# A change to a kernel

A Trainium2 kernel in raw Bass. Each change is traced through the code before it is run; then its result is given, and at the end why.

## The inputs

From the reference program:

~~~python
D_MODEL = 1024
BATCH = 1
SEQ = 512
DEPTH = 2
CHUNK = 64
N_META = 16
N_A_LAYERS = DEPTH // 2
N_B_LAYERS = DEPTH - N_A_LAYERS
D_RNN = 3 * D_MODEL // 2
N_LRU_BLOCKS = 16
LRU_BLOCK = D_RNN // N_LRU_BLOCKS
LRU_C = 8.0
CONV_A_WIDTH = 4
N_FOX_HEADS = 16
FOX_HEAD_DIM = D_MODEL // N_FOX_HEADS
Q_BLOCK = 128
D_FF = ((8 * D_MODEL // 3 + 255) // 256) * 256
CONV_F_WIDTH = 3
DN_ALPHA = (2 * DEPTH) ** 0.25
DN_BETA = (8 * DEPTH) ** -0.25
LN_EPS = 1e-5
SSD_D_INNER = D_MODEL
SSD_HEADDIM = 64
SSD_HEADS = SSD_D_INNER // SSD_HEADDIM
SSD_GROUPS = 2
SSD_STATE = 128
SSD_CONV = 5
SSD_CHUNK = 128
MLSTM_D = D_MODEL
MLSTM_HEADS = 8
MLSTM_HEADDIM = MLSTM_D // MLSTM_HEADS
MLSTM_CHUNK = 128
GLA_HEADS = 4
GLA_DK = D_MODEL // 2
GLA_DV = D_MODEL
GLA_HEAD_DK = GLA_DK // GLA_HEADS
GLA_HEAD_DV = GLA_DV // GLA_HEADS
GLA_RANK = 16
GLA_TAU = 16.0
GLA_CHUNK = 64
FFN_DIM = 11 * D_MODEL // 4
FFN_CONV = 3
NORM_EPS = 1e-6
SSD_XBC = SSD_D_INNER + 2 * SSD_GROUPS * SSD_STATE
def setup_inputs(seed=0):
    out = dict(first_inputs(seed))
    for name, value in second_inputs(seed + 1).items():
        if name != "x":
            out[name + "_2"] = value
    return out
def setup_inputs(seed=0):
    import zlib
    import numpy as np
    out = dict(_drawn_inputs(seed))
    spreads = {}
    factors = {'a_b_r': 25.186, 'a_b_i': 8.0, 'ab_ig_bias_2': 8.0}
    for name, (base, spread) in spreads.items():
        noise = np.random.default_rng([zlib.crc32(name.encode()), seed]).standard_normal(out[name].shape)
        drawn = base * np.exp(spread * noise) if base else spread * noise
        out[name] = jnp.asarray(drawn.astype(out[name].dtype))
    for name, factor in factors.items():
        out[name] = (out[name] * factor).astype(out[name].dtype)
    return out
~~~

## The kernel

This version passes the check below. Parts that the changes do not touch are left out, as marked.

~~~python
from contextlib import ExitStack
import concourse.bass as bass
from concourse import mybir
import numpy as np
F32 = mybir.dt.float32
ALU = mybir.AluOpType
ACT = mybir.ActivationFunctionType
AXX = mybir.AxisListType.X
ds = bass.ds
P = 128
D = 1024
KD = D // P
META = 16
SEQ = 512
T1 = META + SEQ
T2 = SEQ
# ... lines 17 to 20 left out
NF = DFF // P
SLOTS = 4
BUFS = 4
# ... lines 24 to 26 left out
UNITS = {}
# ... lines 28 to 33 left out
N_UNITS = _u
COLS = {}
# ... lines 36 to 66 left out
    def loop(self, i, per, begin=0):
        self.n -= begin * per
        self.start, self.per, self.begin = self.n, per, begin
        self.at = i * per
    def end(self, trips):
        assert self.n - self.start == self.per, ("per", self.n - self.start)
        self.n += (trips - 1 + self.begin) * self.per
        self.at = 0
def build(nc, x_t, units, cols, gate_w2, out):
    ctx = ExitStack()
    with ctx:
# ... lines 78 to 81 left out
        X = sb("residual", [P, KD, T1])
        Z = sb("stream", [P, KD, T1])
        A = sb("acts", [P, NF, T1])
        W = sb("w_ring", [P, SLOTS, KD, P])
        PAR = sb("params", [P, N_COLS])
        ID = sb("identity", [P, P])
        ONES = sb("ones", [P, P])
        MEANW = sb("mean_weights", [P, 3, P])
# ... lines 90 to 94 left out
        SMALL = sb("small", [P, 192])
        SCR = sb("scratch", [P, 20200])
        PS = ctx.enter_context(nc.psum_tensor("psum", [P, 8, 512], F32))
        PSF = PS[:, :, :].rearrange("p b c -> p (b c)")
        SQ_AT = 0
        def scratch(at, *shape):
            n = int(np.prod(shape))
            v = SCR[:, at:at + n]
            if len(shape) == 2:
                v = v.rearrange("p (a b) -> p a b", a=shape[0])
            if len(shape) == 3:
                v = v.rearrange("p (a b c) -> p a b c", a=shape[0], b=shape[1])
            return v
        def ps_tile(bank, T, rows=P):
# ... lines 109 to 113 left out
        def col(name, k=0, rows=P):
            if isinstance(k, int):
                return PAR[0:rows, COLS[name] + k:COLS[name] + k + 1]
            return PAR[0:rows, ds(k + COLS[name], 1)]
# ... lines 118 to 120 left out
        tile_free = sem("tile_free")
# ... lines 122 to 133 left out
        def S(name):
            if name not in sems:
                sems[name] = sem(name)
            return sems[name]
# ... lines 138 to 166 left out
        def product_done(i, b, p, q, before=0):
# ... lines 168 to 170 left out
        def copy_done(i, b, n, q, before=0):
            return i * 8 + (8 * (b + 1 - before) + 2 * (n - 1) + q + 1)
        def add_done(i, b, what, q, before=0):
# ... lines 174 to 198 left out
        TILES = {}
# ... lines 200 to 226 left out
                def tile(j):
                    buffer_free("fox", i, 4, j, 4)
                    s = unit(UNITS["fox"], i, 4, j)
                    if j == 2:
                        chunks = [(1, 0, 0, META)] + [(0, P * q, META + P * q, P) for q in range(4)]
                        gemm_tokens(bank(j), s, h, chunks).then_inc(tile_full, 1)
                    else:
                        gemm(bank(j), [(s, 0, KD)], h, T1).then_inc(tile_full, 1)
# ... lines 235 to 297 left out
        def fox_act(act, c, full):
# ... lines 299 to 306 left out
            with act.Fori(0, KD) as i:
# ... lines 308 to 321 left out
                def scaled(n):
# ... lines 323 to 327 left out
                    nc.scalar.activation(fx_o[0:qn, 64 * hh:64 * hh + 64], PS[0:qn, 2, 64 * hh:64 * hh + 64], ACT.Copy,
                                         scale=fx_rs[0:qn, n % 4:n % 4 + 1]).then_inc(S("fx_on"), 1)
                for n, (ch, hh) in enumerate(STEPS):
# ... lines 331 to 336 left out
                    nc.scalar.activation(fx_p[0:qn, n % 2, 0:ke], PSF[0:qn, base:base + ke], ACT.Exp, bias=fx_nm[0:qn, n % 2:n % 2 + 1],
                                         accum_out=fx_sum[0:qn, n % 2:n % 2 + 1]).then_inc(S("fx_exp"), 1)
# ... lines 339 to 396 left out
        NC4 = T2 // P
# ... lines 398 to 422 left out
        def quarters(ap):
            return ap.rearrange("p (j c) -> p j c", j=NC4)
# ... lines 425 to 434 left out
        def ssd_pe(pe, unit, buffer_free, gemm, gemm_tokens, h):
# ... lines 436 to 447 left out
            def tile(name, t):
                buffer_free(name, 0, 0, t, 2)
                s = unit(UNITS[name], 0, 0, t)
                gemm((TILES[name] + t) % 2, [(s, 0, KD)], h, T2).then_inc(tile_full, 1)
# ... lines 452 to 465 left out
            for d, upto in ((0, LOWER), (1, UPPER)):
                half = slice(32 * d, 32 * d + 32)
# ... lines 468 to 473 left out
            for d, rest in ((0, AFTER), (1, PRIOR)):
                half = slice(32 * d, 32 * d + 32)
# ... lines 476 to 556 left out
            def within(hd):
# ... lines 558 to 573 left out
                half = slice(64 * hh, 64 * hh + 64)
# ... lines 575 to 595 left out
        def ssd_act(act, c, full):
# ... lines 597 to 605 left out
            def silu(q):
                act.wait_ge(S("sd_conv"), q + 1)
                if q < 4:
                    dst = sd_b[:, q, :] if q < 2 else sd_c[:, q - 2, :]
# ... lines 610 to 654 left out
            for hd in range(16):
# ... lines 656 to 658 left out
                for d in range(2):
                    for j in range(NC4):
                        at = T2 * d + P * j
                        fall = a.activation(sd_e[:, hd % 2, at:at + P], PS[:, 2 + 2 * (hd % 2) + d, P * j:P * j + P], ACT.Relu,
                                            bias=mx_cs[:, j, 32 * d + hd:32 * d + hd + 1], scale=-1.0)
# ... lines 664 to 678 left out
        def conv_rest(dve, c, b, w0, signal):
            w = lambda k: PAR[:, w0 + k:w0 + k + 1]
            for k in range(1, 5):
                ins = nc.vector.scalar_tensor_tensor(out=sd_y[:, b, :], in0=sd_xp[:, b, k:k + T2], scalar=w(k), in1=sd_y[:, b, :],
# ... lines 683 to 686 left out
        def ssd_dve(dve, c, log1p_of_exp):
# ... lines 688 to 702 left out
            for d in range(2):
                cols_ = slice(32 * d, 32 * d + 16)
                ins = v.scalar_tensor_tensor(out=la[:, :, cols_], in0=dt_cols[:, :, cols_], scalar=-1.0, in1=over(mx_nega[:, 16 * d:16 * d + 16], 16),
                                             op0=ALU.mult, op1=ALU.mult)
            ins.then_inc(S("mx_la"), 1)
            for q in range(12):
                dve.wait_ge(S("sd_tap"), q + 1)
                conv_rest(dve, c, q % 2, COLS["ab_conv"] + 6 * (8 + q if q < 4 else q - 4), "sd_conv")
                if q == 4:
# ... lines 712 to 714 left out
                    for d in range(2):
                        ins = v.tensor_tensor(g_cols[:, :, 32 * d:32 * d + 8], x[:, :, 32 * d + 24:32 * d + 32], mx_cs[:, :, 32 * d + 16:32 * d + 24],
                                              ALU.subtract)
                    ins.then_inc(S("mx_g"), 1)
                if q == 6:
                    for g in range(2):
                        dve.wait_ge(S("sd_cbp"), g + 1)
                        for d, keep in ((0, LOWER), (1, UPPER)):
                            v.tensor_tensor(quarters(sd_cbm[:, g, d, :]), quarters(PS[:, 2 + g, :]), over(keep[:, :], P), ALU.mult).then_inc(S("sd_cbm"), 1)
# ... lines 724 to 730 left out
            for d in range(2):
                own = slice(32 * d, 32 * d + 8)
                ins = v.tensor_tensor(fl_cols[:, :, own], quarters(PS[:, 5, 0:256])[:, :, own], mx_cs[:, :, 32 * d + 16:32 * d + 24], ALU.add)
            ins.then_inc(S("mx_fm"), 1)
# ... lines 735 to 742 left out
            def state(n):
# ... lines 744 to 754 left out
                v.tensor_tensor(now, now, psum, ALU.add).then_inc(S("sd_h"), 1)
# ... lines 756 to 769 left out
            def with_dt(p):
# ... lines 771 to 775 left out
                for d in range(2):
                    at = 32 * d + 2 * p
                    ins = v.tensor_tensor(four(sd_xdt[p % 2][:, d, :, :]), four(sd_xt[:, :, P * p:P * p + P]),
                                          dt_cols[:, :, at:at + 2].rearrange("p j (h o) -> p j h o", o=1).to_broadcast([P, NC4, 2, 64]), ALU.mult)
                ins.then_inc(S("sd_xdt"), 1)
# ... lines 781 to 784 left out
            def output(p):
# ... lines 786 to 788 left out
                dve.wait_ge(tile_free, BUFS + TILES["ssd"] + 8 + p + 1)
                v.tensor_tensor(y, y, A[:, 8 + p, 0:T2], ALU.mult).then_inc(S("sd_out"), 1)
# ... lines 791 to 799 left out
        def ssd_norm(dve, c):
            v = nc.vector
            for g in range(2):
                dve.wait_ge(S("sd_std"), g + 1)
                c(v.reciprocal(sd_rms[:, g, :], sd_rms[:, g, :]))
                for k in range(4 * g, 4 * g + 4):
                    v.scalar_tensor_tensor(out=A[:, k, 0:T2], in0=A[:, k, 0:T2], scalar=col("ssd_norm", k), in1=sd_rms[:, g, :],
                                           op0=ALU.mult, op1=ALU.mult).then_inc(S("sd_norm"), 1)
        def ssd_pool(pool, c):
            g_ = nc.gpsimd
            c(g_.tensor_tensor(sd_sel[0:48, :], ID[0:48, 0:16], ID[0:48, 32:48], ALU.add))
            g_.tensor_tensor(AFTER, UPPER[:, :], ID[:, :], ALU.subtract)
            g_.tensor_tensor(PRIOR, LOWER[:, :], ID[:, :], ALU.subtract)
            g_.tensor_copy(SD_PICK, sd_sel[0:48, :].rearrange("p (h o) -> p h o", o=1).to_broadcast([48, 16, P])).then_inc(S("sd_consts"), 1)
# ... lines 814 to 817 left out
        def mlstm_tile(pe, unit, buffer_free, gemm, gemm_tokens, h, i, j):
            buffer_free("mlstm", i, 4, j, 2)
            s = unit(UNITS["mlstm"], i, 4, j)
            bank = (TILES["mlstm"] + j) % 2
# ... lines 822 to 825 left out
        def mlstm_pe(pe, unit, buffer_free, gemm, gemm_tokens, h):
            tile = lambda i, j: mlstm_tile(pe, unit, buffer_free, gemm, gemm_tokens, h, i, j)
            def head(i, more):
# ... lines 829 to 835 left out
                pe.wait_ge(tile_free, i * 4 + (BUFS + TILES["mlstm"] + 2))
# ... lines 837 to 848 left out
                pe.wait_ge(tile_free, i * 4 + (BUFS + TILES["mlstm"] + 4))
# ... lines 850 to 861 left out
                for t in range(NC4):
                    mm = nc.tensor.transpose(PS[:, 2, P * t:P * t + P], ml_h[:, t, :], ID[:, :])
                mm.then_inc(S("ml_ot"), 1)
            with pe.Fori(0, 7) as i:
# ... lines 866 to 869 left out
        def mlstm_act(act, c, full):
            a = nc.scalar
            act.wait_ge(S("ml_ones"), 1)
            with act.Fori(0, 8) as i:
                bank = lambda j: (TILES["mlstm"] + j) % 2
                full("mlstm", i, 4, 0)
                a.activation(ml_q, PS[:, bank(0), :], ACT.Copy).then_inc(tile_free, 1)
                full("mlstm", i, 4, 1)
                a.activation(ml_k, PS[:, bank(1), :], ACT.Copy, scale=float(P) ** -0.5).then_inc(tile_free, 1)
                for q in range(8):
# ... lines 880 to 882 left out
                    a.activation(ml_d[:, d, j, lo:hi], ml_d[:, d, j, lo:hi], ACT.Exp).then_inc(S("ml_exp"), 1)
                full("mlstm", i, 4, 2)
                a.activation(ml_v[:, :, 0:P], PS[:, bank(2), :].rearrange("p (j c) -> p j c", j=4), ACT.Copy).then_inc(tile_free, 1)
                full("mlstm", i, 4, 3)
                a.activation(ml_o, PS[:, bank(3), :].rearrange("p (j c) -> p j c", j=4), ACT.Sigmoid).then_inc(tile_free, 1)
                for t in range(NC4):
                    act.wait_ge(S("ml_h"), i * 4 + (t + 1))
                    a.activation(ml_sq, ml_h[:, t, :], ACT.Square, accum_out=ml_ss[:, t:t + 1]).then_inc(S("ml_sum"), 1)
                    act.wait_ge(S("ml_sum"), i * 4 + (t + 1))
                a.activation(ml_ss, ml_ss, ACT.Sqrt, bias=SMALL[:, 181:182], scale=1.0 / P).then_inc(S("ml_std"), 1)
                act.wait_ge(S("ml_ot"), i + 1)
                a.activation(A[:, i + 8, 0:T2], PS[:, 2, :], ACT.Copy, scale=col("mlstm_norm", i)).then_inc(S("ml_out"), 1)
        def mlstm_dve(dve, c):
            v = nc.vector
            v.memset(ml_v[:, :, P:P + 1], 1.0).then_inc(S("ml_ones"), 1)
            def head(i, first):
                for q in range(8):
# ... lines 900 to 903 left out
                    v.tensor_scalar(ml_d[:, d, j, lo:hi], PS[:, 2 + d, lo:hi], g_cols[:, j, ds(i + 32 * d, 1)], 0.0,
                                    ALU.add, ALU.min).then_inc(S("ml_arg"), 1)
# ... lines 906 to 913 left out
                for t in range(NC4):
# ... lines 915 to 918 left out
                    for d in range(2):
                        c(v.scalar_tensor_tensor(out=ml_ad[:, d:d + 1], in0=ml_nd[:, d:d + 1], scalar=fl_cols[:, t, ds(i + 32 * d, 1)],
                                                 in1=den[d], op0=ALU.max, op1=ALU.max))
                    c(v.reciprocal(ml_ad, ml_ad))
                    c(v.tensor_scalar(ml_h[:, t, :], PS[:, bank, 0:P], ml_ad[:, 0:1], None, ALU.mult))
                    c(v.scalar_tensor_tensor(out=ml_h[:, t, :], in0=PS[:, bank, 256:256 + P], scalar=ml_ad[:, 1:2], in1=ml_h[:, t, :],
                                             op0=ALU.mult, op1=ALU.add))
                    v.tensor_tensor(ml_h[:, t, :], ml_h[:, t, :], ml_o[:, t, :], ALU.mult).then_inc(S("ml_h"), 1)
                dve.wait_ge(S("ml_std"), i + 1)
                c(v.reciprocal(ml_ss, ml_ss))
                for t in range(NC4):
                    ins = v.tensor_scalar(ml_h[:, t, :], ml_h[:, t, :], ml_ss[:, t:t + 1], None, ALU.mult)
                    if t < NC4 - 1:
                        c(ins)
                ins.then_inc(S("ml_hn"), 1)
            head(0, True)
            with dve.Fori(1, 8) as i:
                c.loop(i, 4 * (1 + 2 + 1 + 2) + 1 + 3, begin=1)
                head(i, False)
            c.end(7)
        def mlstm_pool(pool, c):
            pool.wait_ge(S("sd_out"), 8)
            with pool.Fori(0, 8) as i:
                pool.wait_ge(S("ml_bcast"), i + 1)
                nc.gpsimd.tensor_tensor(ml_m[0:40, :], ML_NEG_M[0:40, :], sd_sel[0:40, ds(i, 1)].to_broadcast([40, T2]), ALU.mult).then_inc(S("ml_rm"), 1)
                for q in range(8):
                    j, d = divmod(q, 2)
                    pool.wait_ge(S("ml_exp"), i * 8 + (q + 1))
                    own = ml_d[:, d, j, P * j:P * j + P]
                    nc.gpsimd.tensor_tensor(own, own, (LOWER, UPPER)[d][:, :], ALU.mult).then_inc(S("ml_mask"), 1)
# ... lines 949 to 959 stand in the diff
        GSTEPS = [[(0, q, q + 1) for q in range(NG - 1)], [(1, q, q - 1) for q in range(NG - 1, 0, -1)]]
        GSTEPS = [s for pair in zip(*GSTEPS) for s in pair]
        NST = len(GSTEPS)
        def gl_rows(ch):
            return slice(GC * (ch % 2), GC * (ch % 2) + GC)
        def gla_pe(pe, unit, buffer_free, gemm, gemm_tokens, h):
            pe.wait_ge(tile_free, BUFS + TILES["gla_pre"])
            s = unit(UNITS["gla_pre"], 0, 0, 0)
            gemm(TILES["gla_pre"] % 2, [(s, 0, KD)], h, T2, 0, 48, ready=lambda k: when("glain", "x", k + 1)).then_inc(tile_full, 1)
            def tile(t):
# ... lines 970 to 989 stand in the diff
                    for j in range(NC4):
                        mm = nc.tensor.transpose(PS[:, 4 + d, P * j:P * j + P], gl_ke[:, d, P * j:P * j + P], ID[:, :])
                    mm.then_inc(S("gl_kp"), 1)
                for d in range(2):
                    for ch in range(NG):
# ... lines 995 to 1075 stand in the diff
            for d, at in ((0, 0), (1, GC - 1)):
                c(v.memset(gl_reset[:, d, :].rearrange("p (a b) -> p a b", b=GC)[:, :, at:at + 1], 0.0))
            for d, keep in ((0, LOWER), (1, UPPER)):
# ... lines 1079 to 1129 stand in the diff
            for q in range(4):
                sp.dma_start(X[:, 2 * q:2 * q + 2, :], x_t[:, 2 * q:2 * q + 2, :]).then_inc(x_loaded[q], 16)
            sp.dma_start(PAR[:, :], cols).then_inc(loaded, 16)
            for b in range(1, SLOTS):
                sp.dma_start(W[:, b, :, :], units[b]).then_inc(w_full[b], 16)
            sp.dma_start(gl_w2[:, :], gate_w2).then_inc(w2_loaded, 16)
            for n in range(SLOTS, N_UNITS):
                sp.wait_ge(*slot_left(n - SLOTS))
                sp.dma_start(W[:, n % SLOTS, :, :], units[n]).then_inc(w_full[n % SLOTS], 16)
            sp.wait_ge(*when("ffn3", "x", KD))
            sp.dma_start(out, X[:, :, META:T1]).then_inc(out_done, 16)
            sp.wait_ge(out_done, 16)
        @block.tensor
        def _(pe):
            def unit(base, i, per, j):
                u = base + j
                slot = u % SLOTS
                if isinstance(i, int):
                    pe.wait_ge(w_full[slot], 16 * ((u + i * per) // SLOTS + 1))
                else:
                    pe.wait_ge(w_full[slot], i * (16 * (per // SLOTS)) + 16 * (u // SLOTS + 1))
                return slot
            def buffer_free(name, i, per, j, bufs):
                pe.wait_ge(tile_free, i * per + (TILES[name] + j + 1 + BUFS - bufs))
            def gemm(bank, slots, rhs, T, m0=0, m1=P, last=True, ready=None):
                for slot, first, count in slots:
                    s = slot if isinstance(slot, int) else slot()
                    for b, t, n in parts(T):
# ... lines 1158 to 1166 left out
            def gemm_tokens(bank, slot, h, chunks):
                for b, c, t, rows in chunks:
                    for k in range(KD):
                        mm = nc.tensor.matmul(PS[0:rows, bank + b, c:c + P], h(k)[:, t:t + rows], W[:, slot, k, :],
                                              start=(k == 0), stop=(k == KD - 1))
                        if k == 0 and (b, c, t, rows) == chunks[-1]:
# ... lines 1173 to 1180 left out
            def quads(i, b, u0, h, T, chunk, src, ready=None):
                H = T // 2
                for p, q in PRODUCTS:
# ... lines 1184 to 1216 left out
                    for k in range(h):
                        if ready and q == 0 and p in (1, 2):
                            pe.wait_ge(*ready(k + (h if p == 2 else 0)))
                        mm = nc.tensor.matmul(out, weights(k), moving(k), start=(p in (1, 2, 5) and k == 0), stop=(k == h - 1),
                                              skip_group_check=(p != 2))
                    mm.then_inc(q_product, 1)
            def down(name, u0, b, chunk, T):
                for c, count in enumerate(KS[name]):
                    with pe.Fori(0, 2) as i:
                        quads(i, b + 2 * c, u0 + KD * c, count // 2, T, chunk + c, lambda k, t, e, c=c: A[:, KD * c + k, t:e])
            def projection(name, T):
                pe.wait_ge(tile_free, BUFS + TILES[name])
                down(name, UNITS[name], BODIES[name], CHUNKS[name], T)
            def norm(name, T, centred, summed=False):
                if centred:
                    pe.wait_ge(tile_free, BUFS + {"lru": TILES["ffn0"], "ffn0": TILES["fox_f"], "fox": TILES["ffn1"], "ffn1": TILES["ssd_pre"]}[name])
                    pe.wait_ge(*when(name, "zsum", KD - 1))
                    for b, t, n in parts(T):
                        mm = nc.tensor.matmul(PS[:, b, 0:n], MEANW[:, 0, :], NORM_MU[:, t:t + n], start=True, stop=True)
                    mm.then_inc(shared("mean", name), 1)
                if summed:
                    pe.wait_ge(tile_free, BUFS + {"mix": TILES["ffn2"], "ffn2": TILES["gla_pre"], "gla": TILES["ffn3"], "ffn3": TILES["end"]}[name])
                    pe.wait_ge(*when(name, "sqsum", KD - 1))
                    nc.tensor.matmul(PS[:, 2, 0:T], MEANW[:, 0, :], NORM_MU[:, 0:T], start=True, stop=True).then_inc(shared("var", name), 1)
                    return
                for k in range(KD):
                    pe.wait_ge(*when(name, "sq", k + 1))
                    for b, t, n in parts(T):
                        mm = nc.tensor.matmul(PS[:, 2 + b, 0:n], MEANW[:, 0, :], A[:, k, t:t + n], start=(k == 0), stop=(k == KD - 1))
                mm.then_inc(shared("var", name), 1)
            def ffn(n, T, h, before):
                name = f"ffn{n}"
                normed = lambda k: when(before, "x", k + 1)
                pe.wait_ge(tile_free, BUFS + TILES[name])
                with pe.Fori(0, NF // 2) as i:
# ... lines 1252 to 1257 left out
            with pe.Fori(0, 4) as i:
# ... lines 1259 to 1310 left out
        def _(act):
            c = Chain(act, s_act)
            credit(act, "ml_out")
            act.sem_inc(tile_free, BUFS)
            act.sem_inc(q_copied, 8)
            def full(name, i, per, j):
                act.wait_ge(tile_full, i * per + (TILES[name] + j + 1))
            def copies(i, b, T):
                H = T // 2
                for n, p, what in ((1, 1, "11"), (2, 6, "12"), (3, 7, "22")):
                    for q in range(2):
                        act.wait_ge(q_product, product_done(i, b, p, q))
                        act.wait_ge(q_added, add_done(i, b, what, q, before=1))
                        nc.scalar.activation(kept(q, n, H), quad_bank(q, p, H), ACT.Copy).then_inc(q_copied, 1)
            def down(name, b, T):
                H = T // 2
                for c in range(len(KS[name])):
                    with act.Fori(0, 2) as i:
                        copies(i, b + 2 * c, T)
                        for q in range(2):
                            act.wait_ge(q_product, product_done(i, b + 2 * c, 4, q))
                            act.wait_ge(q_added, add_done(i, b + 2 * c, "12", q, before=1))
                            nc.scalar.activation(kept(q, 4, H), quad_bank(q, 4, H), ACT.Copy).then_inc(q_copied, 1)
# ... lines 1334 to 1336 left out
            def squares(name, T):
                if T == T2:
                    norm_of = {"mix_out": "mix", "gla_out": "gla"}.get(name, name)
                    for k in range(KD):
                        act.wait_ge(q_added, z_ready(norm_of, k))
                        nc.scalar.activation(scratch(SQ_AT, KD, T2)[:, k, :], Z[:, k, 0:T2], ACT.Square).then_inc(shared("sq", norm_of), 1)
            def norm(name, T, src, centred, ready, ready_n, eps):
                if centred:
                    act.wait_ge(*when(name, "mean", 1))
                    nc.scalar.activation(sv(NORM_MU[:, 0:T], T), ps_tile(0, T), ACT.Copy).then_inc(shared("mu", name), 1)
                spare = 96 + NORMS.index(name)
                nc.scalar.activation(SMALL[:, spare:spare + 1], SMALL[:, eps:eps + 1], ACT.Sqrt)
                for k in range(KD if ready else 0):
                    act.wait_ge(ready, ready_n(k))
                    nc.scalar.activation(A[:, k, 0:T], src(k), ACT.Square).then_inc(shared("sq", name), 1)
                act.wait_ge(*when(name, "var", 1))
                nc.scalar.activation(sv(NORM_R[:, 0:T], T), ps_tile(2, T), ACT.Sqrt, bias=SMALL[:, eps:eps + 1]).then_inc(shared("std", name), 1)
                if centred:
                    for k in range(KD):
                        act.wait_ge(*when(name, "sc", k + 1))
                        nc.scalar.activation(X[:, k, :], Z[:, k, :], ACT.Identity, bias=bias_col(name, k)).then_inc(shared("x", name), 1)
            def bias_col(name, k):
                return {"lru": col("ln1_b", k), "ffn0": col("ln2_b", k), "fox": col("ln1_b", 8 + k), "ffn1": col("ln2_b", 8 + k)}[name]
            def ffn(n, T):
# ... lines 1361 to 1363 left out
                par = COLS[name]
                nc.scalar.activation(SMALL[:, 110 + n:111 + n], SMALL[:, 182:183], ACT.Gelu_apprx_tanh)
                act.wait_ge(*when(name, "pad", 1))
                with act.Fori(0, NF // 2) as i:
                    copies(i, b, T)
                    def tap(j):
                        w0 = 16 * i + (par + 8 * (j // 2) + 4 * (j % 2))
                        nc.scalar.activation(y[:, j, 0:T], xp[:, j, 0:T], ACT.Identity, bias=PAR[:, ds(w0 + 3, 1)],
                                             scale=PAR[:, ds(w0, 1)]).then_inc(shared("tap", name), 1)
# ... lines 1373 to 1393 left out
            with act.Fori(0, 4) as i:
                c.loop(i, 3)
                act.wait_ge(S("lru_act"), i * 3 + 1)
                for j in range(3):
# ... lines 1398 to 1401 left out
                    nc.scalar.activation(rc[:, j, :], xp[:, j, 0:T1], ACT.Identity, bias=PAR[:, ds(w0 + 4, 1)],
                                         scale=PAR[:, ds(w0, 1)]).then_inc(S("lru_tap"), 1)
# ... lines 1404 to 1407 left out
                for g, dst, b in ((0, r, "a_br"), (1, ig, "a_bi")):
                    for j in range(3):
                        full("lru", i, 12, 4 + 3 * g + j)
                        nc.scalar.activation(sv(dst[:, j, :], T1), ps_tile(2 * ((4 + 3 * g + j) % 4), T1), ACT.Sigmoid,
                                             bias=col(b, i * 3 + j)).then_inc(tile_free, 1)
# ... lines 1413 to 1449 left out
        def _(dve):
# ... lines 1451 to 1464 left out
            def moving(chunk, n, h, src, H, T):
                first, second = lambda a, z: src(0, h, a, z), lambda a, z: src(h, 2 * h, a, z)
                t = lambda m: combo(chunk, m, h)[:, :, 0:H]
                if n == 1:
                    if chunk >= 2:
                        dve.wait_ge(q_product, product_done(0, CHUNK_LAST[chunk - 2], 3, 1))
                    ins = v.tensor_tensor(t(1), first(H, T), first(0, H), ALU.subtract)
                if n == 2:
                    dve.wait_ge(q_moving, moving_ready(chunk, 1))
                    ins = v.tensor_tensor(t(2), second(H, T), t(1), ALU.subtract)
                if n == 3:
                    ins = v.tensor_tensor(t(3), second(H, T), first(H, T), ALU.subtract)
                if n == 4:
                    dve.wait_ge(q_moving, moving_ready(chunk, 2))
                    ins = v.tensor_tensor(t(4), second(0, H), t(2), ALU.subtract)
# ... lines 1480 to 1482 left out
            def down(name, T):
                H, chunk = T // 2, CHUNKS[name] + (name in FFNS)
                b = BODIES[name] + (NF // 2 if name in FFNS else 0)
                for part in range(len(KS[name])):
# ... lines 1487 to 1490 left out
                    with dve.Fori(0, 2) as i:
# ... lines 1492 to 1495 left out
                        for what, p, n in (("22", 5, 3), ("11", 2, 1), ("21", 4, 4), ("12", 3, 2)):
                            for q in range(2):
                                m, t = 2 * q + (what[0] == "2"), H * (what[1] == "2")
                                z, x, add = Z[:, i * 4 + m, t:t + H], X[:, i * 4 + m, t:t + H], kept(q, n, H)
# ... lines 1500 to 1555 left out
            def ffn(n, T, before):
# ... lines 1557 to 1559 left out
                par = COLS[name]
# ... lines 1561 to 1668 left out
        def _(pool):
# ... lines 1670 to 1796 left out
        for w, c0, n, into in ((ab, dt0 + 16 * d, 16, 32 * d), (ab, gates0 + 16 + 8 * d, 8, 32 * d + 16), (ab, gates0 + 8 * d, 8, 32 * d + 24)):
# ... lines 1798 to 1875 left out
~~~

## The check

Each version is built for the chip and then run in the instruction-level simulator with its race detector on. The run must end, and the outputs must be finite and agree with the reference within bounds. A version can fail by a data race, a semaphore race, a deadlock, NaN or inf, wrong values, a read of memory that it has not written, or a refusal by the build. The simulator fills memory that was never written with NaN and refuses most reads of bytes that still belong to an earlier tile.

## Change 1, to the kernel above

~~~diff
--- before.py
+++ after.py
@@ -949,11 +949,11 @@
         GC = 64
         NG = T2 // GC
         GLA_HEADS = 4
-        gl_q, gl_k, gl_v, gl_sr = scratch(0, T2), scratch(512, T2), scratch(1024, NC4, 256), scratch(2048, 2, T2)
+        gl_q, gl_k, gl_v, gl_sr = scratch(0, T2), scratch(512, T2), scratch(1024, NC4, 256), scratch(2048, NC4, 256)
         gl_x, gl_ab, gl_bc = scratch(3072, 2, T2), scratch(4096, 2, T2), scratch(5120, 2, T2)
         gl_qi, gl_ki, gl_ke = scratch(6144, 2, T2), scratch(7168, 2, T2), scratch(8192, 2, T2)
         gl_kt, gl_dec, gl_st = scratch(9216, 2, NC4, P), scratch(10240, 2, NG), scratch(10256, 2, NG, 256)
-        gl_att, gl_o, gl_sq, gl_rn = scratch(14352, 2, NC4, GC), scratch(14864, 2, T2), scratch(15888, 2, T2), scratch(16912, T2)
+        gl_att, gl_y, gl_sq, gl_ss = scratch(14352, 2, NC4, GC), scratch(14864, NC4, 256), scratch(15888, NC4, 256), scratch(16912, NC4)
         gl_reset, gl_lr, gl_ws = scratch(17424, 2, T2), scratch(18448, T2), scratch(19472, P)
         gl_w2 = sb("gate_w2_sb", [48, T2])
         gl_mask = scratch(19600, 2, GC)
@@ -970,20 +970,34 @@
                 buffer_free("gla", 0, 0, t, 2)
                 s = unit(UNITS["gla"], 0, 0, t)
                 bank = (TILES["gla"] + t) % 2
-                if t % 6 in (2, 3):
+                if t % 6 >= 2:
                     gemm_tokens(bank, s, h, [(0, P * q, P * q, P) for q in range(NC4)]).then_inc(tile_full, 1)
                 else:
                     gemm(bank, [(s, 0, KD)], h, T2).then_inc(tile_full, 1)
-            tile(0)
-            tile(1)
-            for n in range(GLA_HEADS):
-                pe.wait_ge(S("gl_out"), 2 * n + 1)
+            def logits(n):
                 pe.wait_ge(S("gl_ws"), n + 1)
+                if n > 0:
+                    pe.wait_ge(S("gl_st"), NST * n)
                 apart(pe)
                 for d in range(2):
                     mm = nc.tensor.matmul(PS[:, 2 + d, :], gl_ws[32 * d:32 * d + 16, :], gl_lr[32 * d:32 * d + 16, :], start=True, stop=True)
                 mm.then_inc(S("gl_lg"), 1)
-                for j in range(2, 6):
+            def turn_y(n):
+                pe.wait_ge(S("gl_y"), n + 1)
+                pe.wait_ge(S("gl_lx"), min(2 * n + 4, 2 * GLA_HEADS))
+                for a in range(2):
+                    for j in range(NC4):
+                        mm = nc.tensor.transpose(PS[:, 2 + a, P * j:P * j + P], gl_y[:, j, P * a:P * a + P], ID[:, :])
+                    mm.then_inc(S("gl_yt"), 1)
+            tile(0)
+            tile(1)
+            for n in range(GLA_HEADS):
+                pe.wait_ge(S("gl_zero"), 1)
+                logits(n)
+                tile(6 * n + 2)
+                if n > 0:
+                    turn_y(n - 1)
+                for j in range(3, 6):
                     tile(6 * n + j)
                 pe.wait_ge(S("gl_in"), 2 * n + 2)
                 for d in range(2):
@@ -995,81 +1009,81 @@
                         mm = nc.tensor.matmul(PS[gl_rows(ch), 6 + d, GC * (ch // 2):GC * (ch // 2) + GC], gl_ki[:, d, GC * ch:GC * ch + GC],
                                               gl_qi[:, d, GC * ch:GC * ch + GC], start=True, stop=True)
                     mm.then_inc(S("gl_att"), 1)
-                pe.wait_ge(S("gl_kt"), 2 * n + 2)
-                pe.wait_ge(tile_free, BUFS + TILES["gla"] + 6 * n + 6)
-                for q, (d, ch, to) in enumerate(GSTEPS):
-                    if q >= 2:
-                        pe.wait_ge(S("gl_st"), NST * n + q - 1)
-                    nc.tensor.matmul(PS[:, 2 + q % 2, 0:256], gl_kt[gl_rows(ch), d, ch // 2, :], gl_v[gl_rows(ch), ch // 2, :],
-                                     start=True, stop=True).then_inc(S("gl_u"), 1)
                 if n + 1 < GLA_HEADS:
                     tile(6 * n + 6)
-                pe.wait_ge(S("gl_am"), 2 * n + 2)
-                pe.wait_ge(S("gl_st"), NST * (n + 1))
-                for a in range(2):
-                    for par in range(2):
-                        for ch in range(par, NG, 2):
-                            dst = PS[:, (4, 7)[par] + a * (1, -1)[par], GC * (ch // 2):GC * (ch // 2) + GC]
-                            ds_ = [d for d in range(2) if (ch > 0 if d == 0 else ch < NG - 1)]
-                            for d in range(2):
-                                nc.tensor.matmul(dst, gl_v[gl_rows(ch), ch // 2, P * a:P * a + P], gl_att[gl_rows(ch), d, ch // 2, :],
-                                                 start=(d == 0), stop=False)
-                            for d in ds_:
-                                mm = nc.tensor.matmul(dst, gl_st[:, d, ch, P * a:P * a + P], gl_qi[:, d, GC * ch:GC * ch + GC],
-                                                      start=False, stop=(d == ds_[-1]))
-                    mm.then_inc(S("gl_o"), 1)
-                for a in range(2):
-                    pe.wait_ge(S("gl_sq"), 2 * n + a + 1)
-                    mm = nc.tensor.matmul(PS[:, 2, :], MEANW[:, 2, :], gl_sq[:, a, :], start=(a == 0), stop=(a == 1))
-                mm.then_inc(S("gl_ms"), 1)
+                pe.wait_ge(S("gl_kt"), 2 * n + 2)
+                pe.wait_ge(S("gl_out"), 2 * n + 1)
+                pe.wait_ge(tile_free, BUFS + TILES["gla"] + 6 * n + 4)
+                for q, (d, ch, to) in enumerate(GSTEPS):
+                    if q >= 4:
+                        pe.wait_ge(S("gl_st"), NST * n + q - 3)
+                    nc.tensor.matmul(PS[:, 2 + q % 4, 0:256], gl_kt[gl_rows(ch), d, ch // 2, :],
+                                     gl_v[gl_rows(ch), ch // 2, :], start=True, stop=True).then_inc(S("gl_u"), 1)
                 if n + 1 < GLA_HEADS:
                     tile(6 * n + 7)
+                pe.wait_ge(S("gl_am"), n + 1)
+                pe.wait_ge(S("gl_st"), NST * (n + 1))
+                for ch in range(NG):
+                    nc.tensor.matmul(PS[gl_rows(ch), 4 + ch // 2, 0:256], gl_att[gl_rows(ch), 0, ch // 2, :], gl_v[gl_rows(ch), ch // 2, :],
+                                     start=True, stop=True)
+                for ch in range(NG):
+                    into = [d for d in range(2) if (ch > 0 if d == 0 else ch < NG - 1)]
+                    for d in into:
+                        mm = nc.tensor.matmul(PS[gl_rows(ch), 4 + ch // 2, 0:256], gl_qi[:, d, GC * ch:GC * ch + GC], gl_st[:, d, ch, :],
+                                              start=False, stop=True, skip_group_check=True)
+                    if ch % 2 == 1:
+                        mm.then_inc(S("gl_o"), 1)
+            turn_y(GLA_HEADS - 1)
             pe.wait_ge(S("gl_out"), 8 + 1)
         def gla_act(act, c, full):
             a_ = nc.scalar
             full("gla_pre", 0, 0, 0)
             act.wait_ge(S("gl_zero"), 1)
             a_.activation(gl_lr[0:48, :], PS[0:48, TILES["gla_pre"] % 2, :], ACT.Copy).then_inc(tile_free, 1)
-            with act.Fori(0, 2) as i:
-                c.loop(i, 4)
-                for b in range(2):
-                    bank = lambda j: (TILES["gla"] + j) % 2
-                    act.wait_ge(S("gl_out"), i * 4 + 2 * b + 1)
-                    full("gla", i, 12, 6 * b)
-                    a_.activation(gl_q, PS[:, bank(0), :], ACT.Copy, scale=float(P) ** -0.5).then_inc(tile_free, 1)
-                    full("gla", i, 12, 6 * b + 1)
-                    a_.activation(gl_k, PS[:, bank(1), :], ACT.Copy).then_inc(tile_free, 1)
-                    act.wait_ge(S("gl_lg"), i * 2 + (b + 1))
-                    for d in range(2):
-                        a_.activation(gl_x[:, d, :], PS[:, 2 + d, :], ACT.Identity, bias=col("gate_b", i * 2 + (b + 4 * d))).then_inc(S("gl_lx"), 1)
-                    for d in range(2):
-                        act.wait_ge(S("gl_abs"), i * 4 + (2 * b + d + 1))
-                        c(a_.activation(gl_ab[:, d, :], gl_ab[:, d, :], ACT.Exp, scale=-1.0))
-                        a_.activation(gl_ab[:, d, :], gl_ab[:, d, :], ACT.Ln, bias=SMALL[:, 182:183]).then_inc(S("gl_ln"), 1)
-                    for a in range(2):
-                        full("gla", i, 12, 6 * b + 2 + a)
-                        a_.activation(gl_v[:, :, P * a:P * a + P], PS[:, bank(2 + a), :].rearrange("p (j c) -> p j c", j=4), ACT.Copy).then_inc(tile_free, 1)
-                    for d in range(2):
-                        act.wait_ge(S("gl_cum"), i * 4 + (2 * b + d + 1))
-                        a_.activation(gl_qi[:, d, :], gl_bc[:, d, :], ACT.Exp, scale=1.0 / 16)
-                        a_.activation(gl_ki[:, d, :], gl_bc[:, d, :], ACT.Exp, scale=-1.0 / 16).then_inc(S("gl_exp"), 1)
-                    for a in range(2):
-                        full("gla", i, 12, 6 * b + 4 + a)
-                        a_.activation(gl_sr[:, a, :], PS[:, bank(4 + a), :], ACT.Silu).then_inc(tile_free, 1)
-                    for d in range(2):
-                        act.wait_ge(S("gl_kp"), i * 4 + (2 * b + d + 1))
-                        a_.activation(gl_kt[:, d, :, :], PS[:, 4 + d, :].rearrange("p (j c) -> p j c", j=4), ACT.Copy).then_inc(S("gl_kt"), 1)
-                    for a in range(2):
-                        act.wait_ge(S("gl_o"), i * 4 + (2 * b + a + 1))
-                        for par in range(2):
-                            o = a_.activation(gl_o[:, a, :].rearrange("p (j r c) -> p r j c", j=4, r=2)[:, par],
-                                              PS[:, (4, 7)[par] + a * (1, -1)[par], 0:256].rearrange("p (j c) -> p j c", j=4), ACT.Copy)
-                        o.then_inc(S("gl_oc"), 1)
-                        act.wait_ge(S("gl_oc"), i * 4 + (2 * b + a + 1))
-                        a_.activation(gl_sq[:, a, :], gl_o[:, a, :], ACT.Square).then_inc(S("gl_sq"), 1)
-                    act.wait_ge(S("gl_ms"), i * 2 + (b + 1))
-                    a_.activation(gl_rn, PS[:, 2, :], ACT.Sqrt, bias=SMALL[:, 181:182]).then_inc(S("gl_std"), 1)
-            c.end(2)
+            bank = lambda j: (TILES["gla"] + j) % 2
+            def query_key(n):
+                full("gla", 0, 0, 6 * n)
+                a_.activation(gl_q, PS[:, bank(0), :], ACT.Copy, scale=float(P) ** -0.5).then_inc(tile_free, 1)
+                full("gla", 0, 0, 6 * n + 1)
+                a_.activation(gl_k, PS[:, bank(1), :], ACT.Copy).then_inc(tile_free, 1)
+            def finish(n):
+                for a in range(2):
+                    act.wait_ge(S("gl_yt"), 2 * n + a + 1)
+                    a_.activation(A[:, 2 * n + a, 0:T2], PS[:, 2 + a, :], ACT.Copy, scale=col("gla_norm", 2 * n + a)).then_inc(S("gl_out"), 1)
+            query_key(0)
+            for n in range(GLA_HEADS):
+                act.wait_ge(S("gl_lg"), n + 1)
+                for d in range(2):
+                    a_.activation(gl_x[:, d, :], PS[:, 2 + d, :], ACT.Identity, bias=col("gate_b", n + 4 * d)).then_inc(S("gl_lx"), 1)
+                for d in range(2):
+                    act.wait_ge(S("gl_abs"), 2 * n + d + 1)
+                    a_.activation(gl_ab[:, d, :], gl_ab[:, d, :], ACT.Exp, scale=-1.0).then_inc(S("gl_ex"), 1)
+                for d in range(2):
+                    act.wait_ge(S("gl_ex"), 2 * n + d + 1)
+                    a_.activation(gl_ab[:, d, :], gl_ab[:, d, :], ACT.Ln, bias=SMALL[:, 182:183]).then_inc(S("gl_ln"), 1)
+                for a in range(2):
+                    full("gla", 0, 0, 6 * n + 2 + a)
+                    a_.activation(gl_v[:, :, P * a:P * a + P], quarters(PS[:, bank(2 + a), :]), ACT.Copy).then_inc(tile_free, 1)
+                    if a == 0 and n > 0:
+                        finish(n - 1)
+                for d in range(2):
+                    act.wait_ge(S("gl_cum"), 2 * n + d + 1)
+                    a_.activation(gl_qi[:, d, :], gl_bc[:, d, :], ACT.Exp, scale=1.0 / 16)
+                    a_.activation(gl_ki[:, d, :], gl_bc[:, d, :], ACT.Exp, scale=-1.0 / 16).then_inc(S("gl_exp"), 1)
+                for a in range(2):
+                    full("gla", 0, 0, 6 * n + 4 + a)
+                    a_.activation(gl_sr[:, :, P * a:P * a + P], quarters(PS[:, bank(4 + a), :]), ACT.Silu).then_inc(tile_free, 1)
+                for d in range(2):
+                    act.wait_ge(S("gl_kp"), 2 * n + d + 1)
+                    a_.activation(gl_kt[:, d, :, :], quarters(PS[:, 4 + d, :]), ACT.Copy).then_inc(S("gl_kt"), 1)
+                if n + 1 < GLA_HEADS:
+                    query_key(n + 1)
+                for j in range(NC4):
+                    act.wait_ge(S("gl_o"), NC4 * n + j + 1)
+                    a_.activation(gl_sq[:, j, :], PS[:, 4 + j, 0:256], ACT.Square, accum_out=gl_ss[:, j:j + 1]).then_inc(S("gl_sq"), 1)
+                act.wait_ge(S("gl_sq"), NC4 * (n + 1))
+                a_.activation(gl_ss, gl_ss, ACT.Sqrt, bias=SMALL[:, 181:182], scale=1.0 / 256).then_inc(S("gl_std"), 1)
+            finish(GLA_HEADS - 1)
         def gla_dve(dve, c):
             v = nc.vector
             c(v.memset(gl_reset[:, :, :], 1.0))
@@ -1079,51 +1093,51 @@
                 for par in range(2):
                     r = slice(GC * par, GC * par + GC)
                     c(v.tensor_copy(gl_mask[r, d, :], keep[r, r]))
-            v.memset(gl_rn, 0.0).then_inc(S("gl_zero"), 1)
+            v.memset(gl_y[:, :, :], 0.0).then_inc(S("gl_zero"), 1)
             dve.wait_ge(w2_loaded, 16)
-            with dve.Fori(0, 2) as i:
-                c.loop(i, 2 * (2 * 1 + 2 * 3 + 1 + 2))
-                for b in range(2):
-                    v.tensor_copy(gl_ws[0:48, :], gl_w2[0:48, ds(i * 256 + P * b, P)]).then_inc(S("gl_ws"), 1)
-                    for d in range(2):
-                        dve.wait_ge(S("gl_lx"), i * 4 + (2 * b + d + 1))
-                        v.scalar_tensor_tensor(out=gl_ab[:, d, :], in0=gl_x[:, d, :], scalar=-1.0, in1=gl_x[:, d, :], op0=ALU.mult,
-                                               op1=ALU.max).then_inc(S("gl_abs"), 1)
-                    for d in range(2):
-                        dve.wait_ge(S("gl_ln"), i * 4 + (2 * b + d + 1))
-                        c(v.scalar_tensor_tensor(out=gl_x[:, d, :], in0=gl_x[:, d, :], scalar=0.0, in1=gl_ab[:, d, :], op0=ALU.min, op1=ALU.subtract))
-                        rev = (1, -1)[d]
-                        v.tensor_tensor_scan(gl_bc[:, d, ::rev], gl_reset[:, d, ::rev], gl_x[:, d, ::rev], 0.0, ALU.mult, ALU.add).then_inc(S("gl_cum"), 1)
-                    for d in range(2):
-                        dve.wait_ge(S("gl_exp"), i * 4 + (2 * b + d + 1))
-                        end = (GC - 1, 0)[d]
-                        chunks = lambda ap: ap.rearrange("p (a b) -> p a b", b=GC)
-                        c(v.tensor_copy(gl_dec[:, d, :], chunks(gl_qi[:, d, :])[:, :, end]))
-                        c(v.tensor_tensor(gl_qi[:, d, :], gl_qi[:, d, :], gl_q, ALU.mult))
-                        c(v.tensor_tensor(gl_ki[:, d, :], gl_ki[:, d, :], gl_k, ALU.mult))
-                        v.tensor_tensor(chunks(gl_ke[:, d, :]), chunks(gl_ki[:, d, :]), gl_dec[:, d, :].rearrange("p (a b) -> p a b", b=1).to_broadcast([P, NG, GC]),
-                                        ALU.mult).then_inc(S("gl_in"), 1)
-                    for d in range(2):
-                        dve.wait_ge(S("gl_att"), i * 4 + (2 * b + d + 1))
-                        v.tensor_tensor(gl_att[:, d, :, :], PS[:, 6 + d, 0:256].rearrange("p (a b) -> p a b", b=GC),
-                                        gl_mask[:, d, :].rearrange("p (a b) -> p a b", a=1).to_broadcast([P, NC4, GC]), ALU.mult).then_inc(S("gl_am"), 1)
-                    for q, (d, ch, to) in enumerate(GSTEPS):
-                        dve.wait_ge(S("gl_u"), i * (2 * NST) + (NST * b + q + 1))
-                        u = PS[:, 2 + q % 2, 0:256]
-                        if q < 2:
-                            ins = v.tensor_copy(gl_st[:, d, to, :], u)
-                        else:
-                            dve.wait_ge(S("gl_st"), i * (2 * NST) + (NST * b + q - 1))
-                            ins = v.scalar_tensor_tensor(out=gl_st[:, d, to, :], in0=gl_st[:, d, ch, :], scalar=gl_dec[:, d, ch:ch + 1], in1=u,
-                                                         op0=ALU.mult, op1=ALU.add)
-                        ins.then_inc(S("gl_st"), 1)
-                    dve.wait_ge(S("gl_std"), i * 2 + (b + 1))
-                    c(v.reciprocal(gl_rn, gl_rn))
-                    for a in range(2):
-                        k = i * 4 + (2 * b + a)
-                        c(v.scalar_tensor_tensor(out=gl_o[:, a, :], in0=gl_o[:, a, :], scalar=col("gla_norm", k), in1=gl_rn, op0=ALU.mult, op1=ALU.mult))
-                        v.tensor_tensor(A[:, k, 0:T2], gl_o[:, a, :], gl_sr[:, a, :], ALU.mult).then_inc(S("gl_out"), 1)
-            c.end(2)
+            chunks = lambda ap: ap.rearrange("p (a b) -> p a b", b=GC)
+            v.tensor_copy(gl_ws[0:48, :], gl_w2[0:48, 0:P]).then_inc(S("gl_ws"), 1)
+            for n in range(GLA_HEADS):
+                for d in range(2):
+                    dve.wait_ge(S("gl_lx"), 2 * n + d + 1)
+                    v.scalar_tensor_tensor(out=gl_ab[:, d, :], in0=gl_x[:, d, :], scalar=-1.0, in1=gl_x[:, d, :], op0=ALU.mult,
+                                           op1=ALU.max).then_inc(S("gl_abs"), 1)
+                if n + 1 < GLA_HEADS:
+                    v.tensor_copy(gl_ws[0:48, :], gl_w2[0:48, P * (n + 1):P * (n + 2)]).then_inc(S("gl_ws"), 1)
+                for d in range(2):
+                    dve.wait_ge(S("gl_ln"), 2 * n + d + 1)
+                    c(v.scalar_tensor_tensor(out=gl_x[:, d, :], in0=gl_x[:, d, :], scalar=0.0, in1=gl_ab[:, d, :], op0=ALU.min, op1=ALU.subtract))
+                    rev = (1, -1)[d]
+                    v.tensor_tensor_scan(gl_bc[:, d, ::rev], gl_reset[:, d, ::rev], gl_x[:, d, ::rev], 0.0, ALU.mult, ALU.add).then_inc(S("gl_cum"), 1)
+                for d in range(2):
+                    dve.wait_ge(S("gl_exp"), 2 * n + d + 1)
+                    end = (GC - 1, 0)[d]
+                    c(v.tensor_copy(gl_dec[:, d, :], chunks(gl_qi[:, d, :])[:, :, end]))
+                    v.tensor_tensor(gl_qi[:, d, :], gl_qi[:, d, :], gl_q, ALU.mult)
+                    c(v.tensor_tensor(gl_ki[:, d, :], gl_ki[:, d, :], gl_k, ALU.mult))
+                    v.tensor_tensor(chunks(gl_ke[:, d, :]), chunks(gl_ki[:, d, :]), gl_dec[:, d, :].rearrange("p (a b) -> p a b", b=1).to_broadcast([P, NG, GC]),
+                                    ALU.mult).then_inc(S("gl_in"), 1)
+                for d in range(2):
+                    dve.wait_ge(S("gl_att"), 2 * n + d + 1)
+                    c(v.tensor_tensor(gl_att[:, d, :, :], PS[:, 6 + d, 0:256].rearrange("p (a b) -> p a b", b=GC),
+                                      gl_mask[:, d, :].rearrange("p (a b) -> p a b", a=1).to_broadcast([P, NC4, GC]), ALU.mult))
+                v.tensor_tensor(gl_att[:, 0, :, :], gl_att[:, 0, :, :], gl_att[:, 1, :, :], ALU.add).then_inc(S("gl_am"), 1)
+                for q, (d, ch, to) in enumerate(GSTEPS):
+                    dve.wait_ge(S("gl_u"), NST * n + q + 1)
+                    u = PS[:, 2 + q % 4, 0:256]
+                    if q < 2:
+                        ins = v.tensor_copy(gl_st[:, d, to, :], u)
+                    else:
+                        dve.wait_ge(S("gl_st"), NST * n + q - 1)
+                        ins = v.scalar_tensor_tensor(out=gl_st[:, d, to, :], in0=gl_st[:, d, ch, :], scalar=gl_dec[:, d, ch:ch + 1], in1=u,
+                                                     op0=ALU.mult, op1=ALU.add)
+                    ins.then_inc(S("gl_st"), 1)
+                dve.wait_ge(S("gl_std"), n + 1)
+                c(v.reciprocal(gl_ss, gl_ss))
+                for j in range(NC4):
+                    ins = v.scalar_tensor_tensor(out=gl_y[:, j, :], in0=PS[:, 4 + j, 0:256], scalar=gl_ss[:, j:j + 1], in1=gl_sr[:, j, :],
+                                                 op0=ALU.mult, op1=ALU.mult)
+                ins.then_inc(S("gl_y"), 1)
         @block.sync
         def _(sp):
             sp.dma_start(W[:, 0, :, :], units[0]).then_inc(w_full[0], 16)
~~~

### Trace

1. Hunks in order.
 - Buffers: `gl_sr` becomes `scratch(2048, NC4, 256)`; `gl_o` and `gl_rn` give way to `gl_y` (14864, 1024 floats) and `gl_ss` (16912, 4 floats). No extent grows.
 - PE, first part: tiles with `t % 6 >= 2` use `gemm_tokens`; new `logits` and `turn_y` use banks 2 and 3, with semaphores `gl_y` and `gl_yt`.
 - PE, second part: the state products `gl_u` rotate over banks 2 to 5; outputs are token-major in banks 4 to 7; `gl_ms` and `gl_oc` go.
 - ACT: unrolled; `query_key`, `finish`, `gl_ex`; squares with `accum_out`; `gl_out` now comes from ACT.
 - DVE: unrolled; `gl_ws` is prefetched, masked scores of both directions are summed, `gl_y` is written from PSUM.

2. Layout and arithmetic. `gemm_tokens` leaves token rows and 128 channels per quarter, so `quarters(PS[:, bank(4 + a), :])` into `gl_sr[:, :, P*a:P*a+P]` gives [token, j, channel]. Scores hold s on partitions and t on columns, so lhsT=`gl_att` and rhs=`gl_v` give [t, v]; `gl_qi` against `gl_st` gives [t, v] too. Summing the two masked scores before one product equals the two former products. The mean moves to `scale=1.0 / 256` over a free-axis sum. `gla_norm` is per channel and is applied after the transpose, where channels are partitions. The values agree.

3. Do accumulation bits hold? `start=True` on chunk 0 covers bank 4, partitions 0-63; chunk 1 covers 64-127. The Trainium skill's PSUM page says a first matmul clears bits over the bank and the 32-partition quadrants written, so chunk 1 does not clear chunk 0. The later `start=False` products name exactly the same rows and columns, so they add. `into` is [1] for ch 0, both for ch 1 to 6, [0] for ch 7, so `mm` is always bound, `gl_o` rises four per head, and the unwritten `gl_st[:, 0, 0]` and `gl_st[:, 1, 7]` are not read.

4. Do chunks 0 and 1 collide? They have K=64 in row tiles 0 and 64 and target one bank. The same page quotes the vendor against different row tiles in one bank at once, yet its measured collision is per bank and quadrant, and here the outputs occupy quadrants 0-1 and 2-3. The former code used separate banks by parity, but its outputs spanned all 128 partitions. Left as a residual risk, not a finding.

5. Banks 2 and 3. Head 0: logits, then U. Head 1: `logits(1)` waits `gl_st` NST = 14, so all U reads are done. `turn_y(0)` waits `gl_y` 1 and `gl_lx` 4, so ACT has read both logits. U of head 1 waits `gl_out` 3, the credit plus two `finish(0)` copies. Last: `turn_y(3)` waits `gl_lx` min(10, 8) = 8, and head 3's U reads ended at the output's wait for `gl_st` 56. Every reuse has its wait.

6. Banks 4 to 7. `gl_kp` transposes write 4 and 5, then scores 6 and 7. In head n they follow `turn_y(n-1)`, which waits `gl_y`, after DVE's last PSUM read. U in banks 4 and 5 follows `gl_kt` 2n+2, after ACT's reads. Bank reuse: q=4 waits `gl_st` 14n+1, the step that read q=0; q=13 waits 14n+10, the one that read q=9. Outputs wait `gl_am` n+1 and `gl_st` 14(n+1). DVE reads banks 4-7 only after `gl_std`, which follows ACT's wait for all four `gl_sq`. No two engines share a bank.

7. SBUF overwrites.
 - `gl_q`: `query_key(n+1)` follows `gl_kp` of head n, itself behind `gl_in` 2n+2.
 - `gl_v` and `gl_qi` of head n: behind `full` of tile 6n+2, issued on PE after head n-1's outputs; matmuls complete in program order.
 - `gl_sr` of head n: behind `finish(n-1)`, which needs `gl_y`.
 - `gl_ws`: rewritten after DVE's `gl_lx` 2n+2, when both logits products were already read.
 - `gl_ss` and `gl_y`: next writes come after `gl_o` of the next head, behind `turn_y`.
 - U's reads of `gl_v` need tiles 6n+2 and 6n+3 freed: `6 * n + 4`.

8. Same-engine pairs. `Ln` after `Exp` waits `gl_ex`; `Sqrt` after the accumulator outputs waits `gl_sq`. On DVE the score sum follows two `c(...)`, and `gl_y` follows `c(v.reciprocal(...))`. `gl_qi`'s product lost its `c`, yet nothing on DVE reads it next; the following `gl_ki` product is chained and `gl_in` comes later on the FIFO queue, so PE's wait covers it.

9. Legality. `scalar_tensor_tensor` for `gl_y` has one PSUM input and SBUF `gl_sr`. The ACT Copy takes a per-partition `scale`, legal for ACTIVATE. Transposes are fp32 into 512 columns. Net semaphores rise by one.

10. Cycles? Head 0: PE tiles 0, 1, logits, tile 2 after `query_key(0)`; ACT frees 2 and 3, letting 4 and 5 go; ACT then waits `gl_cum`, which DVE gives without PE. Tile 6 needs tile 4 freed, tile 7 needs tile 5; both precede `query_key(1)`. In a middle head ACT's `finish(n-1)` waits `gl_yt`, and PE issues `turn_y` right after tile 6n+2, before any tile needing that free. Head 3 issues no further tiles and ends with `finish(3)`. No cycle.

11. `gl_out` ownership. The credit's line is left out. PE's waits 1, 3, 5, 7 each precede, through U and `gl_y`, the next ACT pair, so ACT's first increment cannot stand in for the credit. The projection's readers of A on other engines are left out. `c.loop` and `c.end` left together, and unrolled counts need neither.

12. `gl_lr` before `logits(0)`: tile 1's `buffer_free` needs the `gla_pre` free, assuming `gla` follows it by one tile.

13. Weighing: no fault found. The riskiest new access is U in banks 2 and 3 over the transposed `gl_y`, closed by `pe.wait_ge(S("gl_out"), 2 * n + 1)`. Step 4 and the unseen consumers of `gl_out` stay as doubts. The forecast is a pass.

Verdict before the run: it passes the check (chance of passing: 82 in 100).

### Result

The version passed the check. It also gave the right result on a Trainium2 chip.

## Why change 1 passed

A near version failed with a data race:

~~~text
PsumBankConflict: PSUM bank conflict (core 0): DVE READ(psum) and the earlier PE WRITE(psum) both use PSUM bank 2, partitions 0-31, and nothing orders them: the earlier instruction is PE instruction #6881 and engine DVE is only synchronized with PE instructions through #6878.
Prior Instruction I-5422 :  PE Matmult out=[dt.float32@psum_set+1280:[[4096, 128], [1, 256]]] in=[dt.float32@scratch_set+1792:[[20200, 64], [1, 256]], dt.float32@scratch_set+10112:[[20200, 64], [1, 128]]] start_tensor_calc=True stop_tensor_calc=True tile_size=(64, 128) tile_position=(0, 0)  update:S[gl_u]++1
[cut]
~~~

From that version to this one:

~~~diff
--- before.py
+++ after.py
@@ -963,11 +963,4 @@
         def gl_rows(ch):
             return slice(GC * (ch % 2), GC * (ch % 2) + GC)
-        GPLACE = []
-        for _, ch, _ in GSTEPS:
-            own = [q for q, (bank, _, _) in enumerate(GPLACE) if bank == ch % 2]
-            GPLACE.append((ch % 2, len(own) % 2, own[-2] if len(own) > 1 else None))
-        def gl_u(q):
-            bank, half, _ = GPLACE[q]
-            return PS[:, 2 + bank, 256 * half:256 * half + 256]
         def gla_pe(pe, unit, buffer_free, gemm, gemm_tokens, h):
             pe.wait_ge(tile_free, BUFS + TILES["gla_pre"])
@@ -1023,20 +1016,20 @@
                 pe.wait_ge(tile_free, BUFS + TILES["gla"] + 6 * n + 4)
                 for q, (d, ch, to) in enumerate(GSTEPS):
-                    if GPLACE[q][2] is not None:
-                        pe.wait_ge(S("gl_st"), NST * n + GPLACE[q][2] + 1)
-                    nc.tensor.matmul(gl_u(q), gl_kt[gl_rows(ch), d, ch // 2, :],
+                    if q >= 4:
+                        pe.wait_ge(S("gl_st"), NST * n + q - 3)
+                    nc.tensor.matmul(PS[:, 2 + q % 4, 0:256], gl_kt[gl_rows(ch), d, ch // 2, :],
                                      gl_v[gl_rows(ch), ch // 2, :], start=True, stop=True).then_inc(S("gl_u"), 1)
                 if n + 1 < GLA_HEADS:
                     tile(6 * n + 7)
                 pe.wait_ge(S("gl_am"), n + 1)
+                pe.wait_ge(S("gl_st"), NST * (n + 1))
                 for ch in range(NG):
                     nc.tensor.matmul(PS[gl_rows(ch), 4 + ch // 2, 0:256], gl_att[gl_rows(ch), 0, ch // 2, :], gl_v[gl_rows(ch), ch // 2, :],
-                                     start=True, stop=False)
-                pe.wait_ge(S("gl_st"), NST * (n + 1))
+                                     start=True, stop=True)
                 for ch in range(NG):
                     into = [d for d in range(2) if (ch > 0 if d == 0 else ch < NG - 1)]
                     for d in into:
                         mm = nc.tensor.matmul(PS[gl_rows(ch), 4 + ch // 2, 0:256], gl_qi[:, d, GC * ch:GC * ch + GC], gl_st[:, d, ch, :],
-                                              start=False, stop=(d == into[-1]), skip_group_check=True)
+                                              start=False, stop=True, skip_group_check=True)
                     if ch % 2 == 1:
                         mm.then_inc(S("gl_o"), 1)
@@ -1132,5 +1125,5 @@
                 for q, (d, ch, to) in enumerate(GSTEPS):
                     dve.wait_ge(S("gl_u"), NST * n + q + 1)
-                    u = gl_u(q)
+                    u = PS[:, 2 + q % 4, 0:256]
                     if q < 2:
                         ins = v.tensor_copy(gl_st[:, d, to, :], u)
~~~

The easiest place to break was the state products. PE writes each `gl_u` product while DVE still reads earlier ones. Here product q lands in `PS[:, 2 + q % 4, 0:256]`, so four neighbours hold four banks, and `pe.wait_ge(S("gl_st"), NST * n + q - 3)` holds PE until DVE has consumed product q-4, the bank's last tenant.

The near version put two products in one bank, in halves, and only waited for the half's own earlier tenant. Its `GPLACE` gives q=0 (ch 0) bank 2 half 0, and q=3 (ch 6) bank 2 half 1 with no wait. The message's PE write starts at 1280 = 2·512 + 256, with `gl_v` at 1792 (ch // 2 = 3, partitions from 0) and `gl_kt` at 10112 (d=1), which is q=3. DVE is synchronized only through #6878, three before #6881, so its read is likely the `tensor_copy` of q=0. Disjoint columns do not help: the message orders by bank and partitions, and the PSUM page says the same, by bank × quadrant.

Because the products now reach banks 4 and 5, `pe.wait_ge(S("gl_st"), NST * (n + 1))` also stands before the first output matmul into banks 4 to 7. The near version on a chip: not run.

The trace in hindsight. The forecast was right. Step 6 decided it: its waits for q=4 (14n+1) and q=13 (14n+10) recount correctly, and this is the place the near version broke, though step 13 ranked another access as riskiest.

Step 6 is false in "DVE reads banks 4-7 only after `gl_std`": DVE earlier reads the scores in banks 6 and 7, and U in banks 4 and 5 for q = 2, 3, 6, 7, 10, 11. Those reads are closed by `gl_am` and `gl_st`.

Step 10 is false in "tile 2 after `query_key(0)`": `buffer_free` with 2 buffers needs only tile 0 freed, the first of its two copies.

Steps 11 and 12 rested on left-out lines. Step 4's doubt about row tiles is answered for the chip by the right result there, not by the simulator.

To carry over. When PE products are packed or rotated through PSUM while another engine reads them, check for each write that the last read of anything in that bank and quadrant is waited for, not just of the same columns.
